# A change to a kernel

A Trainium2 kernel in raw Bass. Each change is traced through the code before it is run; then its result is given, and at the end why.

## The inputs

From the reference program:

~~~python
D_MODEL = 1024
BATCH = 1
SEQ = 1024
DEPTH = 1
D_MIX = D_MODEL
D_REC = D_MIX // 2
N_REC_BLOCKS = 8
REC_BLOCK = D_REC // N_REC_BLOCKS
CONV_WIDTH = 4
RGLRU_C = 8.0
D_ATT = D_MIX - D_REC
HEAD_DIM = 64
N_HEADS = D_ATT // HEAD_DIM
Q_BLOCK = 128
D_IN_PROJ = 2 * D_REC + 3 * D_ATT + N_HEADS
N_EXPERTS = 32
TOP_K = 4
D_EXPERT = D_MODEL
SWIGLU_LIMIT = 7.0
SWIGLU_ALPHA = 1.702
EXPERT_BLOCK = 128
EPS = 1e-6
kernel_name = "hybrid_rglru_fox_moe_layer"
_drawn_inputs = setup_inputs
def setup_inputs(seed: int = 0) -> dict:
    key = jax.random.key(seed)
    ks = jax.random.split(key, 24)
    f32 = jnp.float32
    L = DEPTH
    def nrm(k, shape, scale):
        return jax.random.normal(k, shape, f32) * scale
    a0 = jax.random.uniform(ks[9], (L, D_REC), f32, 0.9, 0.999)
    sig = a0 ** (1.0 / RGLRU_C)
    rg_lambda = jnp.log(sig) - jnp.log1p(-sig)
    return {
        "x": nrm(ks[0], (BATCH, SEQ, D_MODEL), 1.0),
        "ln1_w": 1.0 + nrm(ks[1], (L, D_MODEL), 0.02),
        "w_in": nrm(ks[2], (L, D_MODEL, D_IN_PROJ), D_MODEL ** -0.5),
        "conv_w": nrm(ks[3], (L, CONV_WIDTH, D_REC), CONV_WIDTH ** -0.5),
        "conv_b": nrm(ks[4], (L, D_REC), 0.02),
        "w_rg_a": nrm(ks[5], (L, N_REC_BLOCKS, REC_BLOCK, REC_BLOCK), REC_BLOCK ** -0.5),
        "b_rg_a": nrm(ks[6], (L, D_REC), 0.02),
        "w_rg_i": nrm(ks[7], (L, N_REC_BLOCKS, REC_BLOCK, REC_BLOCK), REC_BLOCK ** -0.5),
        "b_rg_i": nrm(ks[8], (L, D_REC), 0.02),
        "rg_lambda": rg_lambda,
        "b_forget": jax.random.uniform(ks[10], (L, N_HEADS), f32, 1.0, 4.0),
        "q_norm_w": 1.0 + nrm(ks[11], (L, HEAD_DIM), 0.02),
        "k_norm_w": 1.0 + nrm(ks[12], (L, HEAD_DIM), 0.02),
        "rec_out_norm_w": 1.0 + nrm(ks[13], (L, D_REC), 0.02),
        "attn_out_norm_w": 1.0 + nrm(ks[14], (L, D_ATT), 0.02),
        "w_out": nrm(ks[15], (L, D_MIX, D_MODEL), D_MIX ** -0.5),
        "ln2_w": 1.0 + nrm(ks[16], (L, D_MODEL), 0.02),
        "w_router": nrm(ks[17], (L, D_MODEL, N_EXPERTS), D_MODEL ** -0.5),
        "b_router": nrm(ks[18], (L, N_EXPERTS), 0.01),
        "w_gate_up": nrm(ks[19], (L, N_EXPERTS, D_MODEL, 2 * D_EXPERT), D_MODEL ** -0.5),
        "b_gate_up": nrm(ks[20], (L, N_EXPERTS, 2 * D_EXPERT), 0.02),
        "w_down": nrm(ks[21], (L, N_EXPERTS, D_EXPERT, D_MODEL), D_EXPERT ** -0.5),
        "b_down": nrm(ks[22], (L, N_EXPERTS, D_MODEL), 0.02),
    }
def setup_inputs(seed=0):
    import zlib
    import numpy as np
    out = dict(_drawn_inputs(seed))
    spreads = {}
    factors = {'b_rg_a': 4.714,
     'b_rg_i': 4.983,
     'q_norm_w': 2.759,
     'k_norm_w': 2.759,
     'b_gate_up': 6.825,
     'b_down': 7.832}
    for name, (base, spread) in spreads.items():
        noise = np.random.default_rng([zlib.crc32(name.encode()), seed]).standard_normal(out[name].shape)
        drawn = base * np.exp(spread * noise) if base else spread * noise
        out[name] = __import__('jax').numpy.asarray(drawn.astype(out[name].dtype))
    for name, factor in factors.items():
        out[name] = (out[name] * factor).astype(out[name].dtype)
    return out
~~~

## The kernel

This version passes the check below. Parts that the changes do not touch are left out, as marked.

~~~python
from contextlib import ExitStack
import concourse.bass as bass
from concourse import mybir
P = 128
D = 1024
S = 1024
T = S // P
KT = D // P
DR = 512
CT = DR // P
H, HD = 8, 64
TAPS = 4
E_, TOPK = 32, 4
CHUNK = 256
NB = CHUNK // P
# ... lines 16 to 18 left out
EPS = 1e-6
# ... lines 20 to 25 left out
KIB = 1024
# ... lines 27 to 30 left out
        self.eng, self.sem, self.n = eng, sem, 0
# ... lines 32 to 35 left out
def stage_a(nc, m, a):
    with ExitStack() as ctx:
        def at(name, shape, dt, off):
            return nc.alloc_sbuf_tensor_at("A_" + name, shape, dt, offset=m.base + off)
        def sem(name):
            m.done_sems.append(nc.alloc_semaphore(name="A_" + name))
            return m.done_sems[-1]
        def psum(name, shape):
            return ctx.enter_context(nc.psum_tensor("A_" + name, shape, F32))
# ... lines 45 to 56 left out
        gate = at("gate", [P, S], F32, o + 9 * KIB)
        decay = at("decay", [P, S], F32, o + 13 * KIB)
        denom = at("denom", [P, S], F32, o + 17 * KIB)
        rgate = at("rgate", [P, S], F32, o + 21 * KIB)
        igate = at("igate", [P, S], F32, o + 25 * KIB)
# ... lines 62 to 67 stand in the diff
        wf_hi = at("wf_hi", [P, KT, H], F32R, o + 256)
# ... lines 69 to 74 stand in the diff
        f_t = at("f_t", [H, S], F32, 128 * KIB + 28 * KIB + 25 * KIB)
        prm = m.prm
        sm = at("sm", [P, 512], F32, o + 512)
        ln1 = prm[:, 0:8]
        conv_w = prm[:, 8:24].rearrange("p (a c) -> p a c", a=TAPS)
        conv_b = prm[:, 24:28]
        b_a = prm[:, 28:32]
        b_i = prm[:, 32:36]
# ... lines 83 to 88 stand in the diff
        zabs, zexp, zone, zdiff, zmask, zlog = (sm[:, 80 + 64 * i:144 + 64 * i] for i in range(6))
        decay_pos = sm[:, 464:468]
        decay_neg = sm[:, 468:472]
        p_in = [psum(f"p_in{i}", [P, 2, 512]) for i in range(2)]
        p_g = [psum(f"p_g{i}", [P, 2, 512]) for i in range(2)]
# ... lines 94 to 99 left out
        turned, h_hi_s, h_lo_s = sem("turned"), sem("h_hi_s"), sem("h_lo_s")
        whi_s, wlo_s = sem("whi_s"), sem("wlo_s")
        fhi_s, flo_s = sem("fhi_s"), sem("flo_s")
        proj_s = sem("proj_s")
# ... lines 104 to 110 stand in the diff
        dve_step, act_step, pool_step = sem("dve_step"), sem("act_step"), sem("pool_step")
        NW = 20
        def col(n):
            if n < 8:
                return (n // 2) * P + (n % 2) * DR
# ... lines 116 to 130 left out
        def _(pool):
# ... lines 132 to 136 left out
            for row, src in ((40, a.q_norm_w), (41, a.k_norm_w)):
                for half in range(2):
                    pool.dma_start(prm_rows[row:row + 1, half * HD:(half + 1) * HD], src).then_inc(prm_in, 16)
            pool.dma_start(bf[:], a.b_forget[0:1, :].to_broadcast([P, H])).then_inc(prm_in, 16)
            pool.dma_start(wf_st[:], a.w_in[0, :, 5 * DR:5 * DR + H].rearrange("(k p) n -> p k n", p=P)
                           ).then_inc(prm_in, 16)
            step = Chain(pool, pool_step)
            step(pool.memset(m.ident[:], 0.0))
# ... lines 145 to 153 stand in the diff
                                    pattern=[[-1, P]], channel_multiplier=1))
            step(pool.memset(u_pad[:, 0:TAPS], 0.0))
            step(pool.memset(wa[:], 0.0))
            step(pool.memset(wi[:], 0.0))
            pool.memset(sm[:, 480:481], 0.0).then_inc(consts, 1)
            for c in range(CT):
                for half in range(2):
# ... lines 161 to 166 stand in the diff
            step = Chain(act, act_step)
            def split_hi(n):
                act.wait_ge(w_in_s[n % 3], 16 * (n // 3 + 1))
                if n < 16:
                    if n >= 2:
                        act.wait_ge(proj_s, n - 1)
                    act.activation(w_hi[n % 2][:], w_st[n % 3][:], ACT.Copy).then_inc(whi_s, 1)
                else:
                    if n == 16:
                        act.wait_ge(rec_s, CT)
                    act.activation(v_hi[:, :, (n - 16) * P:(n - 15) * P], w_st[n % 3][:], ACT.Copy).then_inc(whi_s, 1)
            def squares(t):
# ... lines 179 to 181 left out
                act.activation(rscale[:], x_rows[:, t, :], ACT.Square, accum_out=ss[:, t:t + 1]).then_inc(squared, 1)
            def root(t):
                act.wait_ge(rstd_pre, t + 1)
                act.activation(rstd[:, t:t + 1], ss[:, t:t + 1], ACT.Sqrt).then_inc(rstd_ok, 1)
            def h_part(g):
                half, k = g // KT, g % KT
                act.wait_ge(turned, g + 1)
                act.activation(h_hi[:, k, half * 512:(half + 1) * 512], p_g[g % 2][:, 0, :], ACT.Copy,
                               scale=ln1[:, k:k + 1]).then_inc(h_hi_s, 1)
# ... lines 191 to 207 left out
            act.activation(wf_hi[:], wf_st[:], ACT.Copy).then_inc(fhi_s, 1)
            def recur(c):
                act.wait_ge(rg_mm, c + 1)
                if c:
                    act.wait_ge(rec_s, c)
                act.activation(rgate[:], p_g[0][:].rearrange("p a b -> p (a b)"), ACT.Sigmoid,
                               bias=b_a[:, c:c + 1]).then_inc(sig_s, 1)
                act.activation(igate[:], p_g[1][:].rearrange("p a b -> p (a b)"), ACT.Sigmoid,
                               bias=b_i[:, c:c + 1]).then_inc(sig_s, 1)
                act.wait_ge(lam_s, 1)
# ... lines 218 to 223 stand in the diff
                act.wait_ge(proj_s, n + 1)
                split_hi(n + 2)
                pin = p_in[n % 2][:].rearrange("p a b -> p (a b)")
                c = n // 2
                if n < 8 and n % 2 == 0:
# ... lines 229 to 231 left out
                    act.activation(u_pad[:, TAPS - 1:TAPS - 1 + S], pin, ACT.Copy).then_inc(u_s, 1)
                    if n == 0:
                        act.wait_ge(f_mm, 1)
                        act.activation(f_t[:], p_g[1][0:H].rearrange("p a b -> p (a b)"), ACT.Copy).then_inc(ft_s, 1)
                        act.wait_ge(lam_abs, 1)
                        act.activation(zexp[:, 0:CT], zabs[:, 0:CT], ACT.Exp, scale=-1.0).then_inc(lam_exp, 1)
                        act.wait_ge(lam_one, 1)
                        act.activation(zlog[:, 0:CT], zone[:, 0:CT], ACT.Ln).then_inc(lam_log, 1)
                    else:
                        recur(c - 1)
                elif n < 8:
                    if c:
                        act.wait_ge(rec_s, c)
                    act.activation(gate[:], pin, ACT.Gelu_apprx_tanh).then_inc(gelu_s, 1)
                else:
                    j = n - 8
                    if j:
# ... lines 249 to 269 stand in the diff
        @block.vector
        def _(dve):
            step = Chain(dve, dve_step)
            def split_lo(n):
# ... lines 274 to 276 left out
                dve.tensor_tensor(lo, w_st[n % 3][:], f32(hi), ALU.subtract).then_inc(wlo_s, 1)
            def log1p_exp(w, turn):
                e, one, diff, mask, log = (q[:, 0:w] for q in (zexp, zone, zdiff, zmask, zlog))
                dve.wait_ge(lam_exp, turn)
                dve.tensor_scalar(one, e, 1.0, None, ALU.add).then_inc(lam_one, 1)
                dve.wait_ge(lam_one, turn)
                step(dve.tensor_scalar(diff, one, -1.0, None, ALU.add))
                step(dve.tensor_scalar(mask, diff, 0.0, None, ALU.is_equal))
                step(dve.tensor_tensor(diff, diff, mask, ALU.add))
                step(dve.reciprocal(diff, diff))
                step(dve.tensor_tensor(diff, diff, e, ALU.mult))
                step(dve.tensor_tensor(mask, mask, e, ALU.mult))
                dve.wait_ge(lam_log, turn)
                step(dve.tensor_tensor(log, log, diff, ALU.mult))
                step(dve.tensor_tensor(log, log, mask, ALU.add))
            def mean(t):
                dve.wait_ge(squared, t + 1)
                step(dve.tensor_scalar(ss[:, t:t + 1], ss[:, t:t + 1], 1.0 / D, EPS, ALU.mult, ALU.add))
                dve.reciprocal(ss[:, t:t + 1], ss[:, t:t + 1]).then_inc(rstd_pre, 1)
# ... lines 296 to 311 left out
            dve.tensor_copy(prm[:], p_g[1][:, 1, 0:50]).then_inc(prm_s, 1)
# ... lines 313 to 325 left out
            dve.tensor_tensor(wf_lo[:], wf_st[:], f32(wf_hi[:]), ALU.subtract).then_inc(flo_s, 1)
            step(dve.tensor_scalar(zdiff[:, 0:CT], lam, -1.0, None, ALU.mult))
            dve.tensor_tensor(zabs[:, 0:CT], zdiff[:, 0:CT], lam, ALU.max).then_inc(lam_abs, 1)
            step(dve.tensor_scalar(z[:, 0:CT], zdiff[:, 0:CT], 0.0, None, ALU.max))
            log1p_exp(CT, 1)
            step(dve.tensor_tensor(z[:, 0:CT], z[:, 0:CT], zlog[:, 0:CT], ALU.add))
# ... lines 332 to 344 stand in the diff
                dve.tensor_tensor(zz, p_g[1][:, 1, 0:T * H].rearrange("p (t h) -> p t h", h=H),
                                  bf[:].unsqueeze(1).to_broadcast([P, T, H]), ALU.add).then_inc(z_s, 1)
            def recur(c):
# ... lines 348 to 358 stand in the diff
                step(dve.tensor_tensor_scan(out=rgate[:], data0=decay[:], data1=igate[:], initial=0.0,
                                            op0=ALU.mult, op1=ALU.add))
                dve.wait_ge(gelu_s, c + 1)
                dve.tensor_tensor(m.rec[:, c, :], rgate[:], gate[:], ALU.mult).then_inc(rec_s, 1)
            for n in range(16):
# ... lines 364 to 380 left out
                        recur(c - 1)
                elif n == 1:
# ... lines 383 to 399 stand in the diff
                pe.matmul(out, hi, xhi, start=first, stop=False)
                pe.matmul(out, hi, xlo, start=False, stop=False)
# ... lines 402 to 404 left out
            pe.transpose(p_g[1][:, 1, 0:50], prm_rows[0:50, :], m.ident[0:50, 0:50]).then_inc(prm_mm, 1)
            def turn(g):
# ... lines 407 to 413 left out
                ins.then_inc(turned, 1)
# ... lines 415 to 418 left out
            def project_all(n):
                pe.wait_ge(wlo_s, n + 1)
                if n >= 2:
                    q = n - 2
                    if q < 8:
# ... lines 424 to 442 stand in the diff
                    pe.wait_ge(z_s, 1)
                else:
                    pe.wait_ge(sig_s, 2 * c)
# ... lines 446 to 450 left out
                ins.then_inc(rg_mm, 1)
# ... lines 452 to 472 left out
            for t in range(T):
                ins = pe.transpose(p_g[1][:, 1, t * H:(t + 1) * H], f_t[:, t * P:(t + 1) * P], m.ident[0:H, 0:H])
            ins.then_inc(f_turned, 1)
            for n in range(2, 16):
                project_all(n)
                if n <= 8 and n % 2 == 0:
# ... lines 479 to 484 stand in the diff
            for t in range(T):
                if t >= 4:
                    pe.wait_ge(v_act, t - 3)
                for k in range(KT):
                    r = slice(t * P, (t + 1) * P)
                    o_ = p_in[(t // 2) % 2][:, t % 2, :]
                    pe.matmul(o_, h_hi[:, k, r], v_hi[:, k, :], start=k == 0, stop=False)
# ... lines 492 to 497 stand in the diff
            return nc.alloc_sbuf_tensor_at("B_" + name, shape, dt, offset=m.base + off)
        def sem(name):
            return ctx.enter_context(nc.semaphore("B_" + name))
        c_key = at("c_key", [P, H, S], F32, 0)
        scores = [at(f"scores{i}", [P, S], F32, (48 + 4 * i) * KIB) for i in range(3)]
        wo_st = at("wo_st", [P, D], F32, 60 * KIB)
        probs_t = [at(f"probs_t{i}", [P, S], F32, (128 + 4 * i) * KIB) for i in range(2)]
        ones = at("ones", [P, 512], F32, 200 * KIB)
# ... lines 506 to 511 stand in the diff
        ones_s, cs_mm, cs_s = sem("ones_s"), sem("cs_mm"), sem("cs_s")
# ... lines 513 to 518 stand in the diff
        NS = len(steps)
        WO_AT = {8 * k + 4: k for k in range(KT)}
# ... lines 521 to 528 left out
        def _(pe):
# ... lines 530 to 538 left out
            pe.wait_ge(cs_s, 2 * H)
# ... lines 540 to 562 left out
            def weigh(n):
# ... lines 564 to 569 left out
                if h == 0 and r >= 2:
                    pe.wait_ge(o_s, r - 1)
# ... lines 572 to 580 left out
                if n:
                    weigh(n - 1)
# ... lines 583 to 588 stand in the diff
                act.wait_ge(neg_s, n + 1)
                act.activation(scores[n % 3][:, 0:L], scores[n % 3][:, 0:L], ACT.Exp, bias=neg_top[:, n:n + 1],
                               accum_out=m.row_sum[:, n:n + 1]).then_inc(exp_s, 1)
                if n % 2 == 0:
# ... lines 593 to 595 left out
                    act.activation(probs_t[n % 2][:, 0:L], p_t[:, 0:L], ACT.Copy).then_inc(turn_act, 1)
                if n in WO_AT:
# ... lines 598 to 603 stand in the diff
            dve.memset(ones[:], 1.0).then_inc(ones_s, 1)
            dve.wait_ge(ones_s, 1)
            for g in range(2 * H):
# ... lines 607 to 610 left out
                dve.tensor_tensor_scan(out=c_key[:, h, half * 512:(half + 1) * 512], data0=ones[:],
                                       data1=p_s[g % 2][:, 0:512],
                                       initial=(c_key[:, h, 511:512] if half else 0.0),
                                       op0=ALU.mult, op1=ALU.add).then_inc(cs_s, 1)
            def subtract(n):
# ... lines 616 to 620 left out
                dve.tensor_tensor_reduce(out=scores[n % 3][:, 0:L], in0=p_s[n % 2][:, 0:L], in1=c_key[:, h, 0:L],
                                         scale=1.0, scalar=-3.0e38, op0=ALU.subtract, op1=ALU.max,
                                         accum_out=top[:, n:n + 1]).then_inc(score_s, 1)
                dve.wait_ge(score_s, n + 1)
                dve.tensor_scalar(neg_top[:, n:n + 1], top[:, n:n + 1], -1.0, None, ALU.mult).then_inc(neg_s, 1)
            def out_rows(r):
                dve.wait_ge(exp_s, H * (r + 1))
# ... lines 628 to 634 left out
            for n in range(NS):
# ... lines 636 to 645 left out
                if n in WO_AT:
                    k = WO_AT[n]
                    dve.wait_ge(wo_hi_s, k + 1)
                    dve.tensor_tensor(m.wo_lo[:, k, :], wo_st[:], f32(m.wo_hi[:, k, :]), ALU.subtract).then_inc(wo_lo_s, 1)
            out_rows(T - 1)
def stage_c(nc, m, a):
    with ExitStack() as ctx:
        def at(name, shape, dt, off):
            return nc.alloc_sbuf_tensor_at("C_" + name, shape, dt, offset=m.base + off)
        def sem(name):
            return ctx.enter_context(nc.semaphore("C_" + name))
        mix_hi = at("mix_hi", [P, 2 * CT, S], F32R, 0)
        mix_lo = at("mix_lo", [P, 2 * CT, S], F32R, 64 * KIB)
        x_res = [at(f"x_res{i}", [P, D], F32, (48 + 4 * i) * KIB) for i in range(2)]
# ... lines 660 to 681 stand in the diff
        dve_step = sem("dve_step")
        block = ctx.enter_context(nc.Block())
        @block.sync
        def _(sp):
# ... lines 686 to 699 left out
            for i in range(2):
                sp.wait_ge(x2_out[i], 16 * (T // 2))
# ... lines 702 to 721 stand in the diff
                act.wait_ge(turned, g + 1)
                act.activation(mix_hi[:, CT + c, half * 512:(half + 1) * 512], p_m[g % 2][:], ACT.Copy,
                               scale=att_w[:, c:c + 1]).then_inc(mix_hi_s, 1)
            for t in range(T):
# ... lines 726 to 732 left out
                act.activation(h2[t % 2][:], x2[t % 2][:], ACT.Square, accum_out=x2_ss[:, t:t + 1]).then_inc(x2_sq, 1)
                act.wait_ge(x2_pre, t + 1)
                act.activation(x2_rs[:, t:t + 1], x2_ss[:, t:t + 1], ACT.Sqrt).then_inc(x2_ok, 1)
# ... lines 736 to 738 left out
                act.activation(h2t[t % 2][:, 0:4, :].rearrange("p k n -> p (k n)"), p_m[0][:], ACT.Copy).then_inc(h2t_s, 1)
                act.activation(h2t[t % 2][:, 4:8, :].rearrange("p k n -> p (k n)"), p_m[1][:], ACT.Copy).then_inc(h2t_s, 1)
# ... lines 741 to 761 stand in the diff
            for g in range(2 * CT):
                c, half = g % CT, g // CT
                r = slice(half * 512, (half + 1) * 512)
                dve.wait_ge(mix_hi_s, CT + g + 1)
                dve.scalar_tensor_tensor(out=mix_lo[:, CT + c, r], in0=p_m[g % 2][:], scalar=att_w[:, c:c + 1],
                                         in1=f32(mix_hi[:, CT + c, r]), op0=ALU.mult, op1=ALU.subtract).then_inc(mix_lo_s, 1)
            dve.wait_ge(in_s, 48)
            def logits(t):
                dve.wait_ge(log_mm, t + 1)
                dve.tensor_tensor(m.logits[:, t, :], p_l[:], br_row[:], ALU.add).then_inc(log_s, 1)
            for t in range(T):
# ... lines 773 to 776 left out
                dve.tensor_tensor(x2[t % 2][:], p_o[t % 2][:], x_res[t % 2][:], ALU.add).then_inc(x2_s, 1)
                dve.wait_ge(x2_sq, t + 1)
                step(dve.tensor_scalar(x2_ss[:, t:t + 1], x2_ss[:, t:t + 1], 1.0 / D, EPS, ALU.mult, ALU.add))
                dve.reciprocal(x2_ss[:, t:t + 1], x2_ss[:, t:t + 1]).then_inc(x2_pre, 1)
                dve.wait_ge(x2_ok, t + 1)
                dve.scalar_tensor_tensor(out=h2[t % 2][:], in0=x2[t % 2][:], scalar=x2_rs[:, t:t + 1], in1=ln2_row[:],
                                         op0=ALU.mult, op1=ALU.mult).then_inc(h2_s, 1)
                if t:
                    logits(t - 1)
# ... lines 786 to 797 stand in the diff
                if g >= 2:
                    pe.wait_ge(mix_lo_s, CT + g - 1)
                for t in range(4):
                    ins = pe.transpose(p_m[g % 2][:, t * P:(t + 1) * P], m.att[:, 4 * half + t, c * P:(c + 1) * P],
                                       m.ident[:])
                ins.then_inc(turned, 1)
            def project(t):
# ... lines 805 to 812 stand in the diff
                    for k in range(2 * CT):
                        o_ = p_o[t % 2][:, w]
# ... lines 815 to 818 left out
            def turn(t):
# ... lines 820 to 822 left out
                else:
                    pe.wait_ge(mix_lo_s, 3 * CT)
# ... lines 825 to 846 left out
def stage_d(nc, m, a):
# ... lines 848 to 851 left out
    with ExitStack() as ctx:
        place = [16 * NSLOT * KIB]
        def at(name, shape, dt):
            n = 4
            for s_ in shape[1:]:
                n *= s_
            off = place[0]
            place[0] += -(-n // 64) * 64
            assert place[0] <= 186 * KIB
            return nc.alloc_sbuf_tensor_at("D_" + name, shape, dt, offset=m.base + off)
        def sem(name):
            return ctx.enter_context(nc.semaphore("D_" + name))
# ... lines 864 to 904 left out
        def _(pool):
# ... lines 906 to 912 left out
            step(pool.affine_select(out=tri[:], in_=ones_b[:], compare_op=ALU.is_gt, fill=0.0, base=0,
                                    pattern=[[1, P]], channel_multiplier=-1))
# ... lines 915 to 1037 left out
def stage_e(nc, m, a, fast):
# ... lines 1039 to 1044 left out
    NG = 8
# ... lines 1046 to 1053 left out
    with ExitStack() as ctx:
        def at(name, shape, dt, off):
            return nc.alloc_sbuf_tensor_at(tag + "_" + name, shape, dt, offset=m.base + off)
        def sem(name):
            return ctx.enter_context(nc.semaphore(tag + "_" + name))
# ... lines 1059 to 1070 left out
        rows = at("rows", [P, NB, D], F32, 144 * KIB)
# ... lines 1072 to 1085 left out
        p_g, p_u, p_d, p_t = ([ctx.enter_context(nc.psum_tensor(f"{tag}_{n}{i}", [P, 2, 256], F32)) for i in range(2)]
                              for n in ("p_g", "p_u", "p_d", "p_t"))
        w_in = m.w_in if fast else [sem(f"w_in{i}") for i in range(NSLOT)]
        hi_s, lo_s, gu_mm, d_mm = sem("hi_s"), sem("lo_s"), sem("gu_mm"), sem("d_mm")
        gate_s, up_s, yt_s, y_rows_s = sem("gate_s"), sem("up_s"), sem("yt_s"), sem("y_rows_s")
        sig_s, prod_s, a_s = sem("sig_s"), sem("prod_s"), sem("a_s")
# ... lines 1092 to 1224 left out
        def _(act):
# ... lines 1226 to 1234 left out
            def y_part(i, j, nb):
# ... lines 1236 to 1239 left out
                for b in range(nb):
                    ins = act.activation(y_rows[:, b, j * CW:(j + 1) * CW], p_t[j % 2][:, b, :], ACT.Copy,
                                         scale=gates[:, b:b + 1])
# ... lines 1243 to 1287 left out
        def _(dve):
            def split_lo(k, c):
                dve.wait_ge(hi_s, k)
                dve.scalar_tensor_tensor(out=w_lo[c % RI][:], in0=staged(c % NG), scalar=SW, in1=w_hi[c % RI][:],
                                         op0=ALU.mult, op1=ALU.subtract,
                                         accum_out=total[:, c % NG:c % NG + 1]).then_inc(lo_s, 1)
# ... lines 1294 to 1483 left out
def stage_f(nc, m, a):
    with ExitStack() as ctx:
        R = 3
        def at(name, shape, dt, off):
            return nc.alloc_sbuf_tensor_at("F_" + name, shape, dt, offset=m.base + off)
        def sem(name):
            return ctx.enter_context(nc.semaphore("F_" + name))
# ... lines 1491 to 1512 left out
        def _(dve):
            step = Chain(dve, step_s)
            for t in range(T):
# ... lines 1516 to 1519 left out
                dve.tensor_tensor(q[:, 0, :], q[:, 0, :], q[:, 4, :], ALU.add).then_inc(sum_s, 1)
class Memory:
    pass
def build(nc, a, stages="ABCDEF"):
    m = Memory()
    m.done_sems = []
    m.base = -(-nc.sbuf_base // 64) * 64
    def at(name, shape, dt, off):
        return nc.alloc_sbuf_tensor_at(name, shape, dt, offset=m.base + off)
    m.qk = at("qk", [P, 2 * CT, S], F32, 64 * KIB)
    m.v = at("v", [P, T, DR], F32, 96 * KIB)
    m.rec = at("rec", [P, CT, S], F32, 112 * KIB)
    m.att = at("att", [P, T, DR], F32, 32 * KIB)
    m.wo_hi = at("wo_hi", [P, KT, D], F32R, 136 * KIB)
    m.wo_lo = at("wo_lo", [P, KT, D], F32R, 168 * KIB)
# ... lines 1535 to 1541 stand in the diff
    m.prm = at("prm", [P, 50], F32, o + 2560)
    m.logits = at("logits", [P, T, E_], F32, 202 * KIB)
    m.x2_d = nc.dram_tensor("x2_rows", (S, D), F32).ap()
    m.expert_d = nc.dram_tensor("expert_rows", (TOPK * S, D), F32).ap()
# ... lines 1546 to 1553 left out
    m.bounds = at("bounds", [1, NV], I32, o + 5 * KIB)
    m.n_items = m.bounds[:, NV - 1:NV]
# ... lines 1556 to 1561 stand in the diff
        with nc.Block():
            pass
# ... lines 1564 to 1595 left out
~~~

## The check

Each version is built for the chip and then run in the instruction-level simulator with its race detector on. The run must end, and the outputs must be finite and agree with the reference within bounds. A version can fail by a data race, a semaphore race, a deadlock, NaN or inf, wrong values, a read of memory that it has not written, or a refusal by the build. The simulator fills memory that was never written with NaN and refuses most reads of bytes that still belong to an earlier tile. The race detector takes semaphore waits and drains, with what follows from them, as order. Queue order serves between TensorE's matmuls and transposes, except in the row-tile case below; on another engine it does not order a compute instruction's write after an earlier compute instruction's read, whatever the distance. It also counts as data races, when nothing orders them, two engines on one PSUM bank and 32-partition quadrant, reads included; two matmuls from different row tiles of one tiling mode into one bank and quadrant; and two Pool instructions in which different Q7 cores both read or both write the same 16 partitions, the cores being counted from each operand's start partition. A wait on an engine's compute instruction covers its earlier compute instructions. Most reads of SBUF or PSUM bytes last written under another tensor's name are refused, padding included.

## Change 1, to the kernel above

~~~diff
--- before.py
+++ after.py
@@ -62,6 +62,7 @@
         o += 32 * KIB
         square = at("square", [P, S], F32, o)
         conv = [square, conv_odd]
+        NR = 4 * CT
         rscale = at("rscale", [P, S], F32, o + 4 * KIB)
         o += 8 * KIB
         wf_st = at("wf_st", [P, KT, H], F32, o)
@@ -69,6 +70,10 @@
         wf_lo = at("wf_lo", [P, KT, H], F32R, o + 512)
         wa = at("wa", [P, CT, P], F32, o + 1024)
         wi = at("wi", [P, CT, P], F32, o + 3072)
+        rs_b = at("rs_b", [3 * 32, S], BF16, o + 1024)
+        head_rows = at("head_rows", [3 * 32, 2 * CT, P], BF16, o + 3072)
+        rs = at("rs", [NR, S], F32, 140 * KIB)
+        rec_sq, rec_rs = denom, rscale
         o += 5 * KIB
         prm_rows = at("prm_rows", [P, P], F32, 188 * KIB)
         bf = at("bf", [P, H], F32, o)
@@ -83,6 +88,7 @@
         lam = prm[:, 36:40]
         qn = prm[:, 40:41]
         kn = prm[:, 41:42]
+        rec_w = prm[:, 42:46]
         ss = sm[:, 0:8]
         rstd = sm[:, 8:16]
         z = sm[:, 16:80]
@@ -104,7 +110,9 @@
         u_s, conv_s, gelu_s = sem("u_s"), sem("conv_s"), sem("gelu_s")
         rg_mm, sig_s, tanh_s, var_s, sqrt_s, rec_s = (sem(n) for n in
                                                       ("rg_mm", "sig_s", "tanh_s", "var_s", "sqrt_s", "rec_s"))
-        qk_s, ms_mm, ms_s, rs_s, qkn_s = (sem(n) for n in ("qk_s", "ms_mm", "ms_s", "rs_s", "qkn_s"))
+        qk_s, sq_s, ms_mm, ms_s, rs_s, qkn_s = (sem(n) for n in ("qk_s", "sq_s", "ms_mm", "ms_s", "rs_s", "qkn_s"))
+        tables, hi_s, mid_s, rest_s, rs_mm = (sem(n) for n in ("tables", "hi_s", "mid_s", "rest_s", "rs_mm"))
+        rec_sq_s, rec_mm, rec_ms, rec_root = (sem(n) for n in ("rec_sq_s", "rec_mm", "rec_ms", "rec_root"))
         v_mm, v_act, f_mm, ft_s, f_turned, z_s = (sem(n) for n in ("v_mm", "v_act", "f_mm", "ft_s", "f_turned", "z_s"))
         lam_abs, lam_exp, lam_one, lam_log, lam_s = (sem(n) for n in
                                                      ("lam_abs", "lam_exp", "lam_one", "lam_log", "lam_s"))
@@ -145,9 +153,9 @@
             step(pool.affine_select(out=m.ident[:], in_=m.ident[:], compare_op=ALU.not_equal, fill=1.0, base=0,
                                     pattern=[[-1, P]], channel_multiplier=1))
             step(pool.tensor_copy(m.ident_b[:], m.ident[:]))
-            step(pool.memset(m.head_ones[:], 0.0))
-            step(pool.memset(m.head_ones[0:HD, 0:HD], 1.0 / HD))
-            step(pool.memset(m.head_ones[HD:P, HD:P], 1.0 / HD))
+            step(pool.memset(m.head_cols[:], 0.0))
+            step(pool.memset(m.head_cols[0:HD, NR - 2:NR - 1], 1.0 / HD))
+            step(pool.memset(m.head_cols[HD:P, NR - 1:NR], 1.0 / HD))
             step(pool.memset(m.rec_ones[:], 1.0 / DR))
             step(pool.memset(m.mask_b[:], 0.0))
             step(pool.affine_select(out=m.mask_b[:], in_=m.mask_b[:], compare_op=ALU.is_ge, fill=-1e30, base=0,
@@ -161,6 +169,16 @@
                     lo, hi = half * HD, (half + 1) * HD
                     pool.dma_start(wa[lo:hi, c, lo:hi], a.w_rg_a[0, 2 * c + half]).then_inc(wblk_in, 16)
                     pool.dma_start(wi[lo:hi, c, lo:hi], a.w_rg_i[0, 2 * c + half]).then_inc(wblk_in, 16)
+            pool.wait_ge(rg_mm, CT)
+            step(pool.memset(rs_b[:], 0.0))
+            step(pool.memset(head_rows[:], 0.0))
+            for q in range(3):
+                rows = head_rows[32 * q:32 * (q + 1)].rearrange("p j (h c) -> p (j h) c", h=2)
+                ins = pool.affine_select(out=rows, in_=rows, compare_op=ALU.not_equal, fill=1.0, base=0,
+                                         pattern=[[-1, NR], [0, HD]], channel_multiplier=1)
+                if q < 2:
+                    step(ins)
+            ins.then_inc(tables, 1)
         N_PRM = 14 * 16
         @block.scalar
         def _(act):
@@ -218,6 +236,7 @@
                 act.wait_ge(sig_s, 2 * c + 1)
                 step(act.activation(decay[:], rgate[:], ACT.Exp, scale=decay_neg[:, c:c + 1]))
                 act.activation(rgate[:], rgate[:], ACT.Tanh, scale=decay_pos[:, c:c + 1]).then_inc(tanh_s, 1)
+                act.activation(denom[:], decay[:], ACT.Square).then_inc(tanh_s, 1)
                 act.wait_ge(var_s, c + 1)
                 act.activation(denom[:], denom[:], ACT.Sqrt).then_inc(sqrt_s, 1)
             for n in range(16):
@@ -249,21 +268,33 @@
                         act.wait_ge(ms_mm, j)
                     act.activation(m.qk[:, j, :], pin, ACT.Copy).then_inc(qk_s, 1)
                     act.wait_ge(qk_s, j + 1)
-                    act.activation(square[:], m.qk[:, j, :], ACT.Square).then_inc(act_step, 1)
-                    step.n += 1
+                    act.activation(square[:], m.qk[:, j, :], ACT.Square).then_inc(sq_s, 1)
                     if j == 0:
                         recur(CT - 1)
-                    else:
-                        act.wait_ge(ms_s, j)
-                        act.activation(rscale[:], rscale[:], ACT.Sqrt).then_inc(rs_s, 1)
+                    elif j <= CT:
+                        if j == 1:
+                            act.wait_ge(rec_s, CT)
+                        if j > 1:
+                            act.wait_ge(rec_mm, j - 1)
+                        act.activation(rec_sq[:], m.rec[:, j - 1, :], ACT.Square).then_inc(rec_sq_s, 1)
+                    if j == 1:
+                        act.wait_ge(lam_abs, 2)
+                        act.activation(zexp, zabs, ACT.Exp, scale=-1.0).then_inc(lam_exp, 1)
+                    elif j == 2:
+                        act.wait_ge(lam_one, 2)
+                        act.activation(zlog, zone, ACT.Ln).then_inc(lam_log, 1)
+                    elif j == 6:
+                        act.wait_ge(rec_ms, 1)
+                        act.activation(rec_rs[:], rec_rs[:], ACT.Sqrt).then_inc(rec_root, 1)
             for n in (18, 19):
                 split_hi(n)
-            act.wait_ge(ms_s, 8)
-            act.activation(rscale[:], rscale[:], ACT.Sqrt).then_inc(rs_s, 1)
-            act.wait_ge(lam_abs, 2)
-            act.activation(zexp, zabs, ACT.Exp, scale=-1.0).then_inc(lam_exp, 1)
-            act.wait_ge(lam_one, 2)
-            act.activation(zlog, zone, ACT.Ln).then_inc(lam_log, 1)
+            act.wait_ge(tables, 1)
+            act.wait_ge(ms_s, 1)
+            act.activation(rs[:], rs[:], ACT.Sqrt).then_inc(rs_s, 1)
+            act.wait_ge(rs_s, 1)
+            act.activation(rs_b[0:NR, :], rs[:], ACT.Copy).then_inc(hi_s, 1)
+            act.wait_ge(rest_s, 1)
+            act.activation(rs_b[32:32 + NR, :], rs[:], ACT.Copy).then_inc(mid_s, 1)
             for t in range(T):
                 act.wait_ge(v_mm, t + 1)
                 act.activation(m.v[:, t, :], p_in[(t // 2) % 2][:, t % 2, :], ACT.Copy).then_inc(v_act, 1)
@@ -332,13 +363,10 @@
             step(dve.tensor_scalar(decay_pos, z[:, 0:CT], 8.0, None, ALU.mult))
             dve.tensor_scalar(decay_neg, z[:, 0:CT], -8.0, None, ALU.mult).then_inc(lam_s, 1)
             def norm_qk(j):
-                dve.wait_ge(ms_mm, j + 1)
-                step(dve.tensor_scalar(rscale[:], p_g[0][:].rearrange("p a b -> p (a b)"), EPS, None, ALU.add))
-                dve.reciprocal(rscale[:], rscale[:]).then_inc(ms_s, 1)
-                dve.wait_ge(rs_s, j + 1)
-                dve.wait_ge(qk_s, j + 1)
-                step(dve.scalar_tensor_tensor(out=m.qk[:, j, :], in0=m.qk[:, j, :], scalar=(qn if j < 4 else kn),
-                                              in1=rscale[:], op0=ALU.mult, op1=ALU.mult))
+                dve.wait_ge(rs_mm, j + 1)
+                dve.scalar_tensor_tensor(out=m.qk[:, j, :], in0=m.qk[:, j, :], scalar=(qn if j < 4 else kn),
+                                         in1=p_g[(j + 1) % 2][:].rearrange("p a b -> p (a b)"),
+                                         op0=ALU.mult, op1=ALU.mult).then_inc(qkn_s, 1)
             def forget():
                 dve.wait_ge(f_turned, 1)
                 zz = z.rearrange("p (t h) -> p t h", h=H)
@@ -348,11 +376,9 @@
                 dve.wait_ge(sig_s, 2 * c + 2)
                 dve.wait_ge(conv_s, c + 1)
                 step(dve.tensor_tensor(igate[:], igate[:], conv[c % 2][:], ALU.mult))
-                dve.wait_ge(tanh_s, c + 1)
-                step(dve.tensor_scalar(denom[:], rgate[:], 1.0, None, ALU.add))
-                step(dve.reciprocal(denom[:], denom[:]))
-                dve.scalar_tensor_tensor(out=denom[:], in0=rgate[:], scalar=2.0, in1=denom[:],
-                                         op0=ALU.mult, op1=ALU.mult).then_inc(var_s, 1)
+                dve.wait_ge(tanh_s, 2 * c + 2)
+                dve.scalar_tensor_tensor(out=denom[:], in0=denom[:], scalar=1.0, in1=rgate[:],
+                                         op0=ALU.add, op1=ALU.mult).then_inc(var_s, 1)
                 dve.wait_ge(sqrt_s, c + 1)
                 step(dve.tensor_tensor(igate[:], igate[:], denom[:], ALU.mult))
                 dve.wait_ge(act_step, c + 1)
@@ -383,17 +409,33 @@
                     forget()
                 elif n == 8:
                     recur(CT - 1)
-                elif n > 8:
-                    norm_qk(n - 9)
+                    dve.wait_ge(z_s, 1)
+                    step(dve.tensor_scalar(zdiff, z, -1.0, None, ALU.mult))
+                    dve.tensor_tensor(zabs, zdiff, z, ALU.max).then_inc(lam_abs, 1)
+                    step(dve.tensor_scalar(z, z, 0.0, None, ALU.min))
+                elif n == 10:
+                    log1p_exp(T * H, 2)
+                    step(dve.tensor_tensor(m.logf[:], z, zlog, ALU.subtract))
+                elif n == 13:
+                    dve.wait_ge(rec_mm, CT)
+                    step(dve.tensor_scalar(rec_rs[:], p_g[1][:].rearrange("p a b -> p (a b)"), EPS, None, ALU.add))
+                    dve.reciprocal(rec_rs[:], rec_rs[:]).then_inc(rec_ms, 1)
+                elif n == 15:
+                    dve.wait_ge(rec_root, 1)
+                    for c in range(CT):
+                        step(dve.scalar_tensor_tensor(out=m.rec[:, c, :], in0=m.rec[:, c, :], scalar=rec_w[:, c:c + 1],
+                                                      in1=rec_rs[:], op0=ALU.mult, op1=ALU.mult))
             split_lo(18)
             split_lo(19)
-            norm_qk(7)
-            dve.wait_ge(z_s, 1)
-            step(dve.tensor_scalar(zdiff, z, -1.0, None, ALU.mult))
-            dve.tensor_tensor(zabs, zdiff, z, ALU.max).then_inc(lam_abs, 1)
-            step(dve.tensor_scalar(z, z, 0.0, None, ALU.min))
-            log1p_exp(T * H, 2)
-            step(dve.tensor_tensor(m.logf[:], z, zlog, ALU.subtract))
+            dve.wait_ge(ms_mm, 2 * CT)
+            step(dve.tensor_scalar(rs[:], p_g[0][0:NR].rearrange("p a b -> p (a b)"), EPS, None, ALU.add))
+            dve.reciprocal(rs[:], rs[:]).then_inc(ms_s, 1)
+            dve.wait_ge(hi_s, 1)
+            dve.tensor_tensor(rs[:], rs[:], rs_b[0:NR, :], ALU.subtract).then_inc(rest_s, 1)
+            dve.wait_ge(mid_s, 1)
+            dve.tensor_tensor(rs_b[64:64 + NR, :], rs[:], rs_b[32:32 + NR, :], ALU.subtract).then_inc(rest_s, 1)
+            for j in range(2 * CT):
+                norm_qk(j)
         @block.tensor
         def _(pe):
             def three(out, hi, lo, xhi, xlo, first, last):
@@ -424,19 +466,34 @@
                         pe.wait_ge(u_s if q % 2 == 0 else gelu_s, q // 2 + 1)
                     else:
                         pe.wait_ge(qk_s, q - 7)
-                        pe.wait_ge(act_step, CT + q - 7)
                 for half in range(2):
                     for k in range(KT):
                         ins = project(n, half, k)
                 ins.then_inc(proj_s, 1)
             def mean_squares(j):
-                pe.wait_ge(act_step, CT + j + 1)
-                if j:
-                    pe.wait_ge(ms_s, j)
+                pe.wait_ge(sq_s, j + 1)
+                if j == 0:
+                    pe.wait_ge(sig_s, 2 * CT)
                 for half in range(2):
-                    ins = pe.matmul(p_g[0][:, half, :], m.head_ones[:], square[:, half * 512:(half + 1) * 512],
-                                    start=True, stop=True)
+                    ins = pe.matmul(p_g[0][0:NR, half, :], m.head_cols[:, NR - 2 - 2 * j:2 * NR - 2 - 2 * j],
+                                    square[:, half * 512:(half + 1) * 512], start=j == 0, stop=j == 2 * CT - 1)
                 ins.then_inc(ms_mm, 1)
+            def rec_squares(c):
+                pe.wait_ge(rec_sq_s, c + 1)
+                for half in range(2):
+                    ins = pe.matmul(p_g[1][:, half, :], m.rec_ones[:], rec_sq[:, half * 512:(half + 1) * 512],
+                                    start=c == 0, stop=c == CT - 1)
+                ins.then_inc(rec_mm, 1)
+            def spread_root(j):
+                if j == 0:
+                    pe.wait_ge(rest_s, 2)
+                    pe.wait_ge(rec_ms, 1)
+                if j >= 2:
+                    pe.wait_ge(qkn_s, j - 1)
+                for half in range(2):
+                    ins = pe.matmul(p_g[(j + 1) % 2][:, half, :], head_rows[:, j, :],
+                                    rs_b[:, half * 512:(half + 1) * 512], start=True, stop=True)
+                ins.then_inc(rs_mm, 1)
             def gates(c):
                 if c == 0:
                     pe.wait_ge(wblk_in, 16 * 4 * CT)
@@ -479,6 +536,8 @@
                     gates(n // 2 - 1)
                 if n > 8:
                     mean_squares(n - 9)
+                if 10 <= n < 10 + CT:
+                    rec_squares(n - 10)
             mean_squares(7)
             pe.wait_ge(wlo_s, NW)
             pe.wait_ge(qk_s, 8)
@@ -492,6 +551,9 @@
                     pe.matmul(o_, h_hi[:, k, r], v_lo[:, k, :], start=False, stop=False)
                     ins = pe.matmul(o_, h_lo[:, k, r], v_hi[:, k, :], start=False, stop=k == KT - 1)
                 ins.then_inc(v_mm, 1)
+                if 3 <= t < 7:
+                    spread_root(2 * t - 6)
+                    spread_root(2 * t - 5)
 def stage_b(nc, m, a):
     with ExitStack() as ctx:
         def at(name, shape, dt, off):
@@ -506,6 +568,7 @@
         top = at("top", [P, T * H], F32, 202 * KIB)
         neg_top = at("neg_top", [P, T * H], F32, 202 * KIB + 256)
         row_inv = at("row_inv", [P, T * H], F32, 202 * KIB + 512)
+        bin_ = at("bin", [P, DR], BF16, 202 * KIB + 768)
         p_s = [ctx.enter_context(nc.psum_tensor(f"B_p_s{i}", [P, S], F32)) for i in range(2)]
         p_t = ctx.enter_context(nc.psum_tensor("B_p_t", [P, S], F32))
         p_o = [ctx.enter_context(nc.psum_tensor(f"B_p_o{i}", [P, DR], F32)) for i in range(2)]
@@ -513,6 +576,7 @@
         score_mm, score_s, neg_s, exp_s = sem("score_mm"), sem("score_s"), sem("neg_s"), sem("exp_s")
         turn_mm, turn_act, turn_dve, pv_mm = sem("turn_mm"), sem("turn_act"), sem("turn_dve"), sem("pv_mm")
         o_s, wo_in, wo_hi_s, wo_lo_s = sem("o_s"), sem("wo_in"), sem("wo_hi_s"), sem("wo_lo_s")
+        att_sq = sem("att_sq")
         dve_step = sem("dve_step")
         order = list(range(T - 1, -1, -1))
         steps = [(i, h) for i in order for h in range(H)]
@@ -583,6 +647,12 @@
             weigh(NS - 1)
         @block.scalar
         def _(act):
+            def row_squares(r):
+                act.wait_ge(o_s, r + 1)
+                if r:
+                    act.wait_ge(att_sq, r)
+                act.activation(bin_[:], m.att[:, order[r], :], ACT.Square,
+                               accum_out=m.att_ss[:, order[r]:order[r] + 1]).then_inc(att_sq, 1)
             for n in range(NS):
                 i, h = steps[n]
                 L = P * (i + 1)
@@ -598,6 +668,9 @@
                     k = WO_AT[n]
                     act.wait_ge(wo_in, 16 * (k + 1))
                     act.activation(m.wo_hi[:, k, :], wo_st[:], ACT.Copy).then_inc(wo_hi_s, 1)
+                if h == 5 and n // H:
+                    row_squares(n // H - 1)
+            row_squares(T - 1)
         @block.vector
         def _(dve):
             step = Chain(dve, dve_step)
@@ -660,22 +733,19 @@
         ln2_row = at("ln2_row", [P, D], F32, 56 * KIB)
         w_router = at("w_router", [P, KT, E_], F32, 60 * KIB)
         br_row = at("br_row", [P, E_], F32, 61 * KIB)
-        bin_ = at("bin", [P, DR], F32, 62 * KIB)
         h2t = [at(f"h2t{i}", [P, KT, P], F32, (96 + 4 * i) * KIB) for i in range(2)]
         x2 = [at(f"x2{i}", [P, D], F32, (104 + 4 * i) * KIB) for i in range(2)]
         h2 = [at(f"h2{i}", [P, D], F32, (128 + 4 * i) * KIB) for i in range(2)]
-        rec_sq = at("rec_sq", [P, S], F32, 104 * KIB)
-        rec_rs = at("rec_rs", [P, S], F32, 108 * KIB)
         sm = at("sm", [P, 64], F32, 200 * KIB)
-        att_ss, att_rs, x2_ss, x2_rs = (sm[:, 8 * i:8 * i + 8] for i in range(4))
-        rec_w, att_w = m.prm[:, 42:46], m.prm[:, 46:50]
+        att_ss = m.att_ss[:]
+        att_rs, x2_ss, x2_rs = (sm[:, 8 * i:8 * i + 8] for i in range(3))
+        att_w = m.prm[:, 46:50]
         p_m = [ctx.enter_context(nc.psum_tensor(f"C_p_m{i}", [P, 512], F32)) for i in range(2)]
         p_o = [ctx.enter_context(nc.psum_tensor(f"C_p_o{i}", [P, D], F32)) for i in range(2)]
         p_l = ctx.enter_context(nc.psum_tensor("C_p_l", [P, E_], F32))
         in_s, x_in = sem("in_s"), [sem(f"x_in{i}") for i in range(2)]
-        att_sq, att_pre, att_ok, att_n = sem("att_sq"), sem("att_pre"), sem("att_ok"), sem("att_n")
-        sq_s, ms_mm, rs_pre, rs_ok = sem("sq_s"), sem("ms_mm"), sem("rs_pre"), sem("rs_ok")
-        rec_n, mix_hi_s, mix_lo_s, turned = sem("rec_n"), sem("mix_hi_s"), sem("mix_lo_s"), sem("turned")
+        att_pre, att_ok, att_n = sem("att_pre"), sem("att_ok"), sem("att_n")
+        mix_hi_s, mix_lo_s, turned = sem("mix_hi_s"), sem("mix_lo_s"), sem("turned")
         out_mm, x2_s, x2_sq, x2_pre, x2_ok = (sem(n) for n in ("out_mm", "x2_s", "x2_sq", "x2_pre", "x2_ok"))
         h2_s, h2_mm, h2t_s, log_mm, log_s = (sem(n) for n in ("h2_s", "h2_mm", "h2t_s", "log_mm", "log_s"))
         x2_out, h2_out = [sem(f"x2_out{i}") for i in range(2)], [sem(f"h2_out{i}") for i in range(2)]
@@ -702,20 +772,9 @@
                 sp.wait_ge(h2_out[i], 16 * (T // 2))
         @block.scalar
         def _(act):
-            for t in range(T):
-                if t:
-                    act.wait_ge(att_sq, t)
-                act.activation(bin_[:], m.att[:, t, :], ACT.Square, accum_out=att_ss[:, t:t + 1]).then_inc(att_sq, 1)
-            for c in range(CT):
-                if c:
-                    act.wait_ge(ms_mm, c)
-                act.activation(rec_sq[:], m.rec[:, c, :], ACT.Square).then_inc(sq_s, 1)
             act.wait_ge(att_pre, 1)
             act.activation(att_rs, att_ss, ACT.Sqrt).then_inc(att_ok, 1)
-            act.wait_ge(rs_pre, 2)
-            act.activation(rec_rs[:], rec_rs[:], ACT.Sqrt).then_inc(rs_ok, 1)
             for g in range(CT):
-                act.wait_ge(rec_n, g + 1)
                 act.activation(mix_hi[:, g, :], m.rec[:, g, :], ACT.Copy).then_inc(mix_hi_s, 1)
             for g in range(2 * CT):
                 c, half = g % CT, g // CT
@@ -741,21 +800,11 @@
         @block.vector
         def _(dve):
             step = Chain(dve, dve_step)
-            dve.wait_ge(att_sq, T)
             step(dve.tensor_scalar(att_ss, att_ss, 1.0 / DR, EPS, ALU.mult, ALU.add))
             dve.reciprocal(att_ss, att_ss).then_inc(att_pre, 1)
             dve.wait_ge(att_ok, 1)
             for t in range(T):
                 dve.tensor_scalar(m.att[:, t, :], m.att[:, t, :], att_rs[:, t:t + 1], None, ALU.mult).then_inc(att_n, 1)
-            dve.wait_ge(ms_mm, CT)
-            for half in range(2):
-                r = slice(half * 512, (half + 1) * 512)
-                step(dve.tensor_scalar(rec_rs[:, r], p_o[0][:, r], EPS, None, ALU.add))
-                dve.reciprocal(rec_rs[:, r], rec_rs[:, r]).then_inc(rs_pre, 1)
-            dve.wait_ge(rs_ok, 1)
-            for c in range(CT):
-                dve.scalar_tensor_tensor(out=m.rec[:, c, :], in0=m.rec[:, c, :], scalar=rec_w[:, c:c + 1],
-                                         in1=rec_rs[:], op0=ALU.mult, op1=ALU.mult).then_inc(rec_n, 1)
             for c in range(CT):
                 dve.wait_ge(mix_hi_s, c + 1)
                 dve.tensor_tensor(mix_lo[:, c, :], m.rec[:, c, :], f32(mix_hi[:, c, :]), ALU.subtract).then_inc(mix_lo_s, 1)
@@ -786,12 +835,6 @@
             logits(T - 1)
         @block.tensor
         def _(pe):
-            for c in range(CT):
-                pe.wait_ge(sq_s, c + 1)
-                for half in range(2):
-                    r = slice(half * 512, (half + 1) * 512)
-                    ins = pe.matmul(p_o[0][:, r], m.rec_ones[:], rec_sq[:, r], start=c == 0, stop=c == CT - 1)
-                ins.then_inc(ms_mm, 1)
             for g in range(2 * CT):
                 c, half = g % CT, g // CT
                 pe.wait_ge(att_n, 4 * half + 4)
@@ -805,8 +848,6 @@
                 pe.wait_ge(mix_lo_s, 3 * CT if t >= 4 else 2 * CT)
                 if t >= 2:
                     pe.wait_ge(x2_s, t - 1)
-                else:
-                    pe.wait_ge(rs_pre, 2)
                 r = slice(t * P, (t + 1) * P)
                 for half in range(2):
                     w = slice(half * 512, (half + 1) * 512)
@@ -1535,7 +1576,7 @@
     o = 204 * KIB
     m.ident = at("ident", [P, P], F32, o)
     m.ident_b = at("ident_b", [P, P], BF16, o + 512)
-    m.head_ones = at("head_ones", [P, P], F32, o + 768)
+    m.head_cols = at("head_cols", [P, 8 * CT - 2], F32, o + 768)
     m.rec_ones = at("rec_ones", [P, P], F32, o + 1280)
     m.mask_b = at("mask_b", [P, P], BF16, o + 1792)
     m.logf = at("logf", [P, T * H], F32, o + 2048)
@@ -1556,6 +1597,7 @@
     m.n_redo = at("n_redo", [1, 1], I32, o + 5 * KIB + 64)
     o = 204 * KIB
     m.row_sum = at("row_sum", [P, T * H], F32, o + 2304)
+    m.att_ss = at("att_ss", [P, T], F32, o + 2816)
     if "A" in stages:
         stage_a(nc, m, a)
         nc.clear_and_free_semaphores(m.done_sems)
~~~

### Trace

1. The diff in order.
 - A, SBUF: `rs_b` and `head_rows` (BF16, 2048 bytes each per partition) lie over `wa` and `wi`. `rs` [16, 1024] F32 lies at 140 KiB. `rec_sq` is `denom` and `rec_rs` is `rscale`. New semaphores are added.
 - Pool: `head_cols` [P, 30] replaces `head_ones`; after `rg_mm`, `rs_b` is zeroed and `head_rows` is built.
 - ScalarE: `tanh_s` rises twice per block. Squares signal `sq_s`. Recurrent squares, the second log1p and roots are moved or added, then `rs_b` parts 0 and 1.
 - VectorE: new variance formula, `logf` work earlier, recurrent norm, `rs`, a third part of `rs_b`, and `norm_qk` reading PSUM.
 - TensorE: `mean_squares` accumulates in 16 rows of `p_g[0]`; `rec_squares` and `spread_root` are new.
 - B: `bin_`, `row_squares`. C: the matching blocks and waits go. Memory: `head_cols`, `m.att_ss`.

2. Placement. `rs_b` takes 1024*2 = 2048 bytes and `head_rows` 8*128*2 = 2048, exactly the sizes of `wa` and `wi` (4*128*4). Pool waits `rg_mm` 4, the last gate matmul, before it overwrites them. Both are memset under their new names over all 96 partitions before use. `m.att_ss` starts at 2816, while `prm` ends at 2560+200 = 2760. `bin_` covers 768 to 1792 bytes after 202 KiB, past `row_inv`'s end at 768. These fit.

3. Does `rs` at 140 KiB overwrite live weights? The declarations of the owners are left out. `rs` is written only after `ms_mm` 8, which follows project 15 on TensorE, so every earlier weight operand below v has been consumed. Nothing printed shows a live reader.

4. Head columns. The two memsets set columns 14 and 15. Slice j starts at 14-2j: j=0 gives 14:30, j=3 gives 8:24, j=7 gives 0:16. The ones land on rows 2j and 2j+1. `start` is true only at j=0 and `stop` at j=7. The interleaved `rec_squares` group uses `p_g[1]`, which is other banks, so neither clears the other. `mean_squares(0)` waits `sig_s` 8, after which no sigmoid still reads either `p_g`.

5. Head rows. The rearranged view is [32, 16, 64]. The pattern gives p minus the head index, and 1.0 is filled where they match. So row 32q+2j+h selects half h of block j; rows 16 to 31 of each group are zero in both operands. Contraction over 96 rows sums three BF16 parts. Each Pool instruction is followed by a `step` or by the final signal.

6. Recurrence. With x = 8·softplus·r, `decay` = exp(-x) and `rgate` = tanh(x). (1+decay²)·tanh(x) = 1-decay², so the new formula agrees. VectorE waits `tanh_s` 2, 4, 6, 8 for c=0..3. `act_step` 4 is now the Exp of recur(3). The write to `denom` follows `rec_s` c, so the old reader has finished.

7. Is `rec_sq` overwritten too soon? At j=1 ScalarE waits `rec_s` 4; at j=2..4 it waits `rec_mm` 1..3. TensorE computes c=0..3 at n=10..13. Then `rec_rs` is formed at VectorE n=13 after `rec_mm` 4, rooted at j=6 after `rec_ms` 1, and used at n=15 after `rec_root` 1. The `m.rec` rewrite comes after `rec_mm` 4, which follows all squares. Ordered.

8. Could the moved log1p deadlock? VectorE signals `lam_abs` 2 at n=8, ScalarE does Exp at j=1 and waits `lam_one` 2 at j=2, and VectorE raises that at n=10. ScalarE's `split_hi(12)` precedes its wait, so the weights VectorE may need at n=10 exist. No cycle appears in the printed lines.

9. Tail loop. VectorE forms `rs`, ScalarE roots it and writes `rs_b[0:16]`, and `hi_s` lets VectorE subtract. `rest_s` 1 lets ScalarE write `rs_b[32:48]`, and `mid_s` lets VectorE write the third part. `spread_root(0)` waits `rest_s` 2 and `rec_ms` 1; j=2 waits `qkn_s` 1, j=7 waits 6. TensorE reaches this at t=3, before any `v_act` wait, so ScalarE need not have copied v. Closed for order.

10. Legality of the operands in that chain. The first subtraction reads `rs[:]` and `rs_b[0:NR, :]`, both starting at partition 0. The second is `dve.tensor_tensor(rs_b[64:64 + NR, :], rs[:], rs_b[32:32 + NR, :], ALU.subtract)`. Its in0 is SBUF from partition 0, quadrant 0; its in1 is SBUF from partition 32, quadrant 1. Does a rule cover this? The Trainium skill's "VectorE: DVE Perf Modes" says the compiler back end compares the start partitions of the SBUF inputs of `tensor_tensor` and refuses the instruction with NCC_IBIR297 when they differ. Neither input is PSUM, so the rule applies. The output at 64 does not matter, nor does any wait: the refusal concerns the operands. The ScalarE copy to `rs_b[32:48]` has a single tensor input and is outside it.

11. `norm_qk` has one SBUF and one PSUM tensor input plus a pointer scalar `qn` or `kn` from partition 0, the same start as `m.qk`; it is legal. `p_g[(j + 1) % 2]` is reused two trips later behind `qkn_s` j-1.

12. Stages B and C. `row_squares(r)` waits `o_s` r+1 at h=5 of the next row; where `out_rows` is called is left out. `accum_out` goes to F32 `m.att_ss`, each column written once, and `bin_` reuse waits `att_sq`. In C the removed waits belonged to removed reads of `p_o[0]` and `rec_rs`; `m.rec` is already normalised in A.

13. Weighing. The arithmetic, banks and semaphores that are printed hold together. The one fault found is step 10's subtraction with SBUF inputs at partitions 0 and 32. It is independent of schedule and would be met when the version is built for the chip, before any simulation. The remaining doubt is whether that back-end check is part of this build. The forecast is a refusal by the build.

Verdict before the run: the build refuses it (chance of passing: 15 in 100).

### Result

The version passed the check. It also gave the right result on a Trainium2 chip.

## Why change 1 passed

A near version failed with a data race:

~~~text
RaceCondition: Single-core race (core 0)
WRITE(A_denom_88) without proper synchronization with prior op READ(A_denom_88) which is DVE instruction #104, but this WRITE is only synchronized with DVE instructions through #103.
Prior Instruction I-742 : DVE TensorTensor wait:S[A_sqrt_s]>=4 out=[dt.float32@A_igate_90_set:[[1024, 128], [1, 1024]]] in=[dt.float32@A_igate_90_set:[[1024, 128], [1, 1024]], dt.float32@A_denom_88_set:[[1024, 128], [1, 1024]]] op=AluOpType.mult  update:S[A_dve_step]++1
[cut]
~~~

From that version to this one:

~~~diff
--- before.py
+++ after.py
@@ -273,5 +273,6 @@
                         recur(CT - 1)
                     elif j <= CT:
-                        act.wait_ge(rec_s, j)
+                        if j == 1:
+                            act.wait_ge(rec_s, CT)
                         if j > 1:
                             act.wait_ge(rec_mm, j - 1)
~~~

The easiest place to break is the reuse of `denom` as `rec_sq`. In `recur(3)` VectorE reads it in `step(dve.tensor_tensor(igate[:], igate[:], denom[:], ALU.mult))`, after `sqrt_s` 4. ScalarE's first recurrent square, at j=1, overwrites the same bytes. `if j == 1: act.wait_ge(rec_s, CT)` holds that write until `rec_s` is 4. That increment comes from VectorE's last multiply of `recur(3)`, after the read, and a wait on an engine's compute instruction covers its earlier compute instructions (rule of the check).

The near version had `act.wait_ge(rec_s, j)`, so j=1 waited only for `rec_s` 1. ScalarE had already passed `rec_s` 3 inside `recur(3)`, so this added nothing. Its latest order was `act.wait_ge(var_s, c + 1)`, likely VectorE #103. The message names the unprotected reader, I-742, #104, which waits `sqrt_s>=4` and reads `A_denom_88`. It does not name the writer, which is likely the j=1 Square.

Later squares inherit the wait at j=1 and add `rec_mm` 1 to 3 for TensorE's reads. A wait for 4 at j=1 makes no cycle: `recur(CT - 1)` on ScalarE is issued at j=0, so VectorE can finish it.

The trace in hindsight. Step 10 went wrong. It quoted `dve.tensor_tensor(rs_b[64:64 + NR, :], rs[:], rs_b[32:32 + NR, :], ALU.subtract)` and counted its partitions rightly: SBUF inputs starting at 0 and 32. It then took the Trainium skill's sentence on NCC_IBIR297 as a refusal this check would make. The build accepted the instruction and the chip gave the right result, so page and result disagree here.

Step 10 also stopped before the hang condition on the same page ("VectorE: DVE Perf Modes"). The next VectorE instruction stands behind `dve.wait_ge(rs_mm, j + 1)`; `rs_mm` follows `pe.wait_ge(rest_s, 2)`, which this subtraction raises. It also has only one SBUF tensor input, the other being PSUM. The printed code therefore closes the hang. It could not alone refute the refusal, and step 13 rightly kept that doubt.

Step 7 had the real protection right: `rec_s` 4 at j=1. Steps 2 and 9 omitted `act.wait_ge(tables, 1)`, which orders ScalarE's `rs_b` writes after Pool's memset. Step 12 was too narrow: of the waits removed in C, `dve.wait_ge(att_sq, T)` guarded `att_ss` and `act.wait_ge(rec_n, g + 1)` guarded `m.rec`, and C still reads both. Their writers now lie in B and A, so for `att_ss` that order has to come from the boundary between the stages. No other count needs correction.

To carry over. When a buffer of a loop's last trip is reused by new work, check that the first reuse waits for the last trip's count, since a wait indexed by the new loop may already be met. For a VectorE instruction with SBUF inputs in different quadrants, also test the page's hang condition against the next VectorE instructions and their waits.
